# A change to a kernel

A Trainium2 kernel in Tile. Each change is traced through the code before it is run; then its result is given, and at the end why.

## The inputs

From the reference program:

~~~python
D_MODEL = 1024
BATCH = 1
SEQ = 512
DEPTH = 1
CHUNK = 64
EPS = 1e-6
POOL_WINDOWS = (2, 4, 8, 16)
POOL_WIDTH = D_MODEL
POOL_GROUP = POOL_WIDTH // len(POOL_WINDOWS)
LRU_WIDTH = D_MODEL
LRU_BLOCKS = 16
LRU_BLOCK = LRU_WIDTH // LRU_BLOCKS
CONV_WIDTH = 4
LRU_C = 8.0
SB_HEADS = 8
SB_HEAD_DIM = 128
SB_WIDTH = SB_HEADS * SB_HEAD_DIM
Q_BLOCK = 128
N_BRANCH = 3
IN_COLS = POOL_WIDTH + LRU_WIDTH + 3 * SB_WIDTH + N_BRANCH * D_MODEL
D_FF = ((8 * D_MODEL + 3 * 256 - 1) // (3 * 256)) * 256
DEPTH_2 = 2
HEAD_DIM = 64
MOBA_HEADS = 8
MOBA_BLOCK = 256
MOBA_TOPK = 3
MOBA_QCHUNK = 16
DIFF_HEADS = 4
DIFF_HEAD_DIM = 64
DIL_HEADS = 8
DIL_CONFIGS = ((128, 1), (512, 4), (2048, 16))
DIL_BLOCK = 128
MLA_HEADS = 4
MLA_Q_RANK = 256
MLA_KV_RANK = 128
MLA_NOPE_DIM = 128
MLA_ROPE_DIM = 64
MLA_V_DIM = 128
ROPE_THETA = 10000.0
REL_BUCKETS = 32
REL_MAX_DIST = 1024
N_BIAS_HEADS = MOBA_HEADS + DIFF_HEADS + DIL_HEADS
D_FF_2 = 2816
CONV_WIDTH_2 = 3
NEG = -1e30
def setup_inputs(seed=0):
    out = dict(first_inputs(seed))
    for name, value in second_inputs(seed + 1).items():
        if name != "x":
            out[name + "_2"] = value
    return out
def setup_inputs(seed=0):
    import zlib
    import numpy as np
    out = dict(_drawn_inputs(seed))
    spreads = {}
    factors = {'norm_mix': 3.035,
     'b_gate': 8.0,
     'b_rg': 8.0,
     'b_ig': 8.0,
     'q_norm': 8.0,
     'k_norm': 8.0,
     'norm_ffn': 3.776,
     'even_norm1_2': 4.173,
     'diff_subln_2': 5.131,
     'odd_norm1_2': 8.0,
     'mla_q_norm_2': 8.0,
     'mla_kv_norm_2': 8.0,
     'ffn_norm_2': 3.43,
     'ffn_conv_b_2': 4.972}
    for name, (base, spread) in spreads.items():
        noise = np.random.default_rng([zlib.crc32(name.encode()), seed]).standard_normal(out[name].shape)
        drawn = base * np.exp(spread * noise) if base else spread * noise
        out[name] = __import__('jax').numpy.asarray(drawn.astype(out[name].dtype))
    for name, factor in factors.items():
        out[name] = (out[name] * factor).astype(out[name].dtype)
    return out
~~~

## The kernel

This version passes the check below. Parts that the changes do not touch are left out, as marked.

~~~python
from contextlib import ExitStack
import numpy as np
import concourse.bass as bass
import concourse.tile as tile
from concourse import mybir
F32 = mybir.dt.float32
F32R = mybir.dt.float32r
BF16 = mybir.dt.bfloat16
AF = mybir.ActivationFunctionType
OP = mybir.AluOpType
PSUM = bass.MemoryType.PSUM
S = 512
# ... lines 13 to 16 left out
RL = 640
DMA_MAX = 2048
PARAMS = [
    ("norm_mix", 8), ("b_gate", 24), ("pool_scale", 8), ("conv_w", 32), ("conv_b", 8), ("b_rg", 8),
# ... lines 21 to 40 left out
class Unit:
    def __init__(self, key, xs, evac, mode="cm", share=None, c0=0):
        self.key, self.xs, self.evac, self.mode = key, xs, evac, mode
        self.share, self.c0 = share, c0
        self.w = None
        self.ps = None
# ... lines 47 to 51 left out
def col(w, k0, nk, c0, nc):
    return (w, k0, nk, c0, nc)
class Program:
    def __init__(self):
        self.steps = []
        self.keys = []
        self.begun = []
    def fn(self, f):
        self.steps.append(("fn", f))
    def load(self, u):
        if u.share is None:
            self.keys.append(u.key)
    def mm(self, u, ks):
        self.steps.append(("mm", u, list(ks)))
    def ev(self, u):
        self.steps.append(("ev", u))
    def dense(self, u, mid=()):
        self.load(u)
        self.mm(u, range(u.key[2]))
        for f in mid:
            self.fn(f)
        self.ev(u)
    def ready(self, u):
        if u.next == 0 and u not in self.begun:
            self.begun.append(u)
            self.load(u)
        self.steps.append(("ready", u))
    def rest(self, u):
        if u not in self.begun:
            self.load(u)
        self.steps.append(("rest", u))
        self.ev(u)
    def stagger(self, us, late=1):
        for u in us:
            self.load(u)
            self.mm(u, range(u.key[2] - late))
        for u in us:
            self.mm(u, range(u.key[2] - late, u.key[2]))
            self.ev(u)
def groups_of(keys):
    out = []
    for i, key in enumerate(keys):
        n = key[2] * key[4]
        if out and out[-1][1] + n <= DMA_MAX:
            out[-1][0].append(i)
            out[-1][1] += n
        else:
            out.append([[i], n])
    return out
class K:
    def __init__(self, tc, ctx, ap):
        self.tc, self.nc, self.ap = tc, tc.nc, ap
        self.T = {}
        self.n = 0
        self.ctx = ctx
    def pools(self):
# ... lines 108 to 115 stand in the diff
        ctx.enter_context(tc.manual_schedule())
    def slot(self, dt=F32):
        self.n += 1
        return self.slot_p.tile([128, 512], dt, tag="slot", name=f"slot{self.n}")
    def tiny(self):
        self.n += 1
        return self.tiny_p.tile([128, 4], F32, tag="tiny", name=f"tiny{self.n}")
    def psum(self):
        self.n += 1
        return self.ps_p.tile([128, 512], F32, tag="ps", name=f"ps{self.n}")
    def par(self, name, i):
        o = POFF[name] + i
        return self.par_t[:, o:o + 1]
    def tables(self):
        self.nc.scalar.preload_act_table_set("natural_log_exp_and_others")
    def plan(self, keys):
        self.keys = keys
        self.groups = groups_of(keys)
        self.offs = []
        o = 0
        for _, n in self.groups:
            self.offs.append(o)
            o += 128 * n
        self.where = {}
        for g, (idx, _) in enumerate(self.groups):
            c = 0
            for i in idx:
                self.where[i] = (g, c)
                c += keys[i][2] * keys[i][4]
        self.next_dma = 0
        self.next_split = 0
# ... lines 147 to 152 stand in the diff
            n = self.groups[g][1]
            t = self.raw_p.tile([128, DMA_MAX], F32, tag="raw", name=f"raw{g}")
            src = self.ap["w"][self.offs[g]:self.offs[g] + 128 * n].rearrange("(p n) -> p n", p=128)
            self.nc.sync.dma_start(out=t[:, :n], in_=src)
            self.raw[g] = t
# ... lines 158 to 164 stand in the diff
            n = self.keys[i][2] * self.keys[i][4]
            w = self.raw[g][:, c:c + n]
# ... lines 167 to 181 stand in the diff
        return (h[:, :nk * n].rearrange("p (k n) -> p k n", k=nk),
                lo[:, :nk * n].rearrange("p (k n) -> p k n", k=nk))
    def emit(self, prog):
        for st in prog.steps:
            if st[0] == "fn":
                st[1]()
            elif st[0] == "mm":
                self.emit_mm(st[1], st[2])
            elif st[0] == "ready":
                u, have = st[1], st[1].xs()
                k = u.next
                while k < u.key[2] and u.key[1] + k in have:
                    k += 1
                if k > u.next or u.w is None:
                    self.emit_mm(u, range(u.next, k))
                u.next = k
            elif st[0] == "rest":
                self.emit_mm(st[1], range(st[1].next, st[1].key[2]))
            else:
                st[1].evac(st[1].ps)
                st[1].ps = st[1].w = None
    def emit_mm(self, u, ks):
        nc = self.nc
        if u.w is None:
            if u.share is None:
                u.w = u.piece = self.take(u.key)
            else:
                u.w = u.share.piece
        wh, wl = u.w
        nk = u.key[2]
        xs = u.xs()
        if u.mode == "cm":
            if u.ps is None:
                u.ps = self.psum()
            for k in ks:
                xh, xl = xs[u.key[1] + k]
                for a, b, f in ((wh, xh, 0), (wh, xl, 1), (wl, xh, 2)):
                    nc.tensor.matmul(u.ps, a[:, k, u.c0:u.c0 + 128], b, start=(k == 0 and f == 0),
                                     stop=(k == nk - 1 and f == 2))
        else:
            first, last, hold = u.mode
            if first:
                hold.extend(self.psum() for _ in range(4))
            u.ps = hold
            for k in ks:
                xh, xl = xs[u.key[1] + k]
                for t in range(4):
                    tt = slice(128 * t, 128 * t + 128)
                    for a, b, f in ((xh, wh, 0), (xh, wl, 1), (xl, wh, 2)):
                        nc.tensor.matmul(hold[t], a[:, tt], b[:, k, :],
                                         start=(first and k == 0 and f == 0),
                                         stop=(last and k == nk - 1 and f == 2))
    def hl_flipped(self, src):
        nc = self.nc
        h, lo = self.slot(F32R), self.slot(F32R)
        nc.scalar.copy(tiled(h), flipped(src))
        nc.vector.tensor_tensor(tiled(lo), flipped(src), tiled(h.bitcast(F32)), op=OP.subtract)
        return h, lo
    def hl(self, src, scale=None):
        nc = self.nc
        h, lo = self.slot(F32R), self.slot(F32R)
        if scale is None:
            nc.scalar.copy(h, src)
            nc.vector.tensor_tensor(lo, src, h.bitcast(F32), op=OP.subtract)
        else:
            nc.scalar.activation(h, src, AF.Copy, scale=scale)
            nc.vector.scalar_tensor_tensor(lo, src, scale, h.bitcast(F32), op0=OP.mult, op1=OP.subtract)
        return h, lo
# ... lines 250 to 252 left out
    def norm_tile(self, x, g):
        nc = self.nc
        self.T["xg"].append(self.hl(x, g))
        sq = self.slot()
        nc.scalar.activation(sq, x, AF.Square)
        if self.T["acc"] is None:
# ... lines 259 to 262 left out
    def rsqrt(self, ps, out, n):
        self.nc.scalar.activation(out, ps, AF.Ln, scale=-1.0 / n, bias=self.eps[:out.shape[0]])
        self.nc.scalar.activation(out, out, AF.Exp, scale=-0.5)
        return out
    def norm_end(self, tok=False, n=1024, acc="acc", rs="rs"):
        nc = self.nc
        ps = self.psum()
        nc.tensor.matmul(ps, self.nones, self.T[acc], start=True, stop=True)
        self.T[rs] = self.rsqrt(ps, self.slot(), n)
        if tok:
            self.norm_tok(n, acc, rs)
        self.T[acc] = None
# ... lines 275 to 280 left out
    def norm_tok(self, n, acc, rs):
        nc = self.nc
        pt = self.psum()
# ... lines 284 to 290 left out
    def mul_rs(self, ps, rs="rs", c=None):
        o = self.slot()
        if c is None:
            self.nc.vector.tensor_tensor(o, ps, self.T[rs], op=OP.mult)
        else:
            self.nc.vector.scalar_tensor_tensor(o, ps, c, self.T[rs], op0=OP.mult, op1=OP.mult)
        return o
    def setup(self):
        nc, ap = self.nc, self.ap
        self.T["x"] = []
        for k in range(8):
            x = self.slot()
            nc.sync.dma_start(out=x, in_=ap["x"][128 * k:128 * k + 128, :])
            self.T["x"].append(x)
            if k == 0:
                self.par_t = self.const.tile([128, NPAR], F32, name="par_t")
                nc.scalar.dma_start(out=self.par_t, in_=ap["par"])
# ... lines 308 to 310 left out
        ct = self.const.tile([128, 640], F32, name="ct")
# ... lines 312 to 314 left out
        self.invpos = self.const.tile([128, 64], F32, name="invpos")
        nc.scalar.dma_start(out=self.invpos, in_=ap["con"][:, COFF["invpos"]:COFF["invpos"] + 64])
        self.eps = self.const.tile([128, 1], F32, name="eps")
        nc.vector.memset(self.eps, EPS)
        self.ident_b = self.const.tile([128, 128], BF16, name="ident_b")
        self.mask_b = self.const.tile([128, 128], BF16, name="mask_b")
        nc.gpsimd.tensor_copy(self.ident_b, self.ident)
        nc.gpsimd.tensor_copy(self.mask_b, msk)
    def small_params(self):
        nc = self.nc
        self.small = self.const.tile([128, 12], F32, name="small")
# ... lines 326 to 330 left out
        nc.scalar.activation(t, t, AF.Ln, bias=1.0)
# ... lines 332 to 334 left out
        nc.vector.tensor_scalar(sm[:, 8:9], self.par("q_norm", 0), 128.0 ** -0.5, None, op0=OP.mult)
        self.gates_w = {}
        for nm in ("w_rg", "w_ig"):
            ts = []
            for half in range(2):
                g = self.slot()
                nc.gpsimd.memset(g, 0.0)
                gv = g.rearrange("p (k c) -> p k c", k=4)
                src = self.ap[nm].rearrange("(k b) i j -> b i k j", b=2)
                for b in range(2):
                    nc.scalar.dma_start(out=gv[64 * b:64 * b + 64, :, 64 * b:64 * b + 64],
                                        in_=src[b, :, 4 * half:4 * half + 4, :])
                ts.append(gv)
            self.gates_w[nm] = ts
    def lru_conv(self, k):
        def f(ps):
            nc = self.nc
            u = self.mul_rs(ps)
            xc = self.slot()
            cw = lambda j: self.par("conv_w", 8 * j + k)
            nc.scalar.activation(xc, u, AF.Identity, scale=cw(3), bias=self.par("conv_b", k))
# ... lines 356 to 361 left out
    def lru_gates(self, k):
        nc = self.nc
        xc = self.T.pop(("xc", k))
        pr, pi = self.psum(), self.psum()
        nc.tensor.matmul(pr, self.gates_w["w_rg"][k // 4][:, k % 4, :], xc, start=True, stop=True)
        nc.tensor.matmul(pi, self.gates_w["w_ig"][k // 4][:, k % 4, :], xc, start=True, stop=True)
        t, i = self.slot(), self.slot()
        nc.scalar.activation(t, pr, AF.Sigmoid, bias=self.par("b_rg", k))
        nc.scalar.activation(i, pi, AF.Sigmoid, bias=self.par("b_ig", k))
        nc.scalar.activation(t, t, AF.Tanh, scale=self.small[:, k:k + 1])
        nc.gpsimd.tensor_tensor(i, i, xc, op=OP.mult)
        self.T["lru", k] = (t, i)
    def lru_q(self, k):
        nc = self.nc
        t, i = self.T["lru", k]
        q = self.slot()
        nc.vector.tensor_scalar(q, t, 1.0, None, op0=OP.add)
        nc.vector.reciprocal(q, q)
        nc.gpsimd.tensor_tensor(i, i, q, op=OP.mult)
        self.T["lru", k] = (t, i, q)
    def lru_sqrt(self, k):
        t = self.T["lru", k][0]
        self.nc.scalar.activation(t, t, AF.Sqrt)
    def lru_scan(self, k):
        nc = self.nc
        t, i, q = self.T.pop(("lru", k))
        nc.vector.scalar_tensor_tensor(i, t, 2.0, i, op0=OP.mult, op1=OP.mult)
        nc.vector.tensor_scalar(q, q, 2.0, -1.0, op0=OP.mult, op1=OP.add)
        h = self.slot()
        nc.vector.tensor_tensor_scan(h, q, i, 0.0, op0=OP.mult, op1=OP.add)
        self.T.setdefault("yl", {})[k] = self.hl(h)
    def pool_evac(self, k):
        def f(ps):
            nc = self.nc
            u = self.mul_rs(ps)
            w = 2 ** (k // 2 + 1)
            s, d = u, 1
            while d < w:
                n = self.slot()
                nc.vector.tensor_copy(n[:, :d], s[:, :d])
                nc.vector.tensor_tensor(n[:, d:], s[:, d:], s[:, :S - d], op=OP.add)
                s, d = n, 2 * d
            p = self.slot()
            nc.vector.scalar_tensor_tensor(p[:, w:], s[:, w:], 1.0 / w, u[:, w:],
                                           op0=OP.mult, op1=OP.subtract)
            g = k // 2
            nc.vector.tensor_tensor(p[:, :w], s[:, :w], self.invpos[:, 16 * g:16 * g + w], op=OP.mult)
            nc.vector.tensor_tensor(p[:, :w], p[:, :w], u[:, :w], op=OP.subtract)
            self.T.setdefault("pp", {})[k] = self.hl(p)
        return f
    def pool_mix_unit(self, g, j, first=None):
        def ev(ps):
# ... lines 414 to 424 stand in the diff
            nc = self.nc
            g = self.T.pop(("gate", br, d))
            nc.vector.tensor_tensor(g, ps, g, op=OP.mult)
            if ("m", d) in self.T:
                nc.gpsimd.tensor_tensor(g, g, self.T["m", d], op=OP.add)
            self.T["m", d] = g
            if then:
                then(d)
        return Unit(col(("w_branch", br), 0, 8, 128 * d, 128), lambda: self.T[y], ev)
    def tok_units(self, w, c0, name, xs, rs="rs", nk=8, step=2):
        hold = []
        us = []
        def ev(last):
            def f(ps):
                if not last:
                    return
                vs = []
                for t in range(4):
                    v = self.slot()
                    self.nc.scalar.activation(v, hold[t], AF.Copy, scale=self.T[rs + "t"][:, 2 * t:2 * t + 1])
                    vs.append(v)
                self.T[name] = vs
                hold.clear()
            return f
        for k in range(0, nk, step):
            last = k + step >= nk
            us.append(Unit(col(w, k, step, c0, 512), xs, ev(last), mode=(k == 0, last, hold)))
        return us
    def sb_unit(self, which, h):
        c0 = 2048 + (1024 if which == "k" else 0) + 128 * h
        def ev(ps):
            q = self.mul_rs(ps)
            sq = self.slot()
            self.nc.scalar.activation(sq, q, AF.Square)
            self.T[which, h] = (q, sq)
        return Unit(col("w_in", 0, 8, c0, 128), self.xg, ev)
    def sb_norm(self, which, h):
        nc = self.nc
        q, sq = self.T[which, h]
        ps = self.psum()
        nc.tensor.matmul(ps, self.nones, sq, start=True, stop=True)
        self.rsqrt(ps, sq, 128)
        g = self.small[:, 8:9] if which == "q" else self.par("k_norm", 0)
        nc.vector.scalar_tensor_tensor(q, q, g, sq, op0=OP.mult, op1=OP.mult)
        self.T[which, h] = q
    PART = {0: (0, 0), 1: (1, 0), 2: (2, 0), 3: (1, 384)}
    PARTN = (512, 512, 256)
    def sb_scores(self, h):
        nc = self.nc
        q, k = self.T.pop(("q", h)), self.T.pop(("k", h))
        z = [self.psum() for _ in range(3)]
# ... lines 476 to 483 left out
        for b in (2, 0, 1):
            n = self.PARTN[b]
            t = self.slot()
            nc.scalar.activation(t[:, :n], z[b][:, :n], AF.Abs)
            nc.scalar.activation(t[:, :n], t[:, :n], AF.Exp, scale=-1.0)
            nc.scalar.activation(t[:, :n], t[:, :n], AF.Ln, bias=1.0)
            nc.vector.scalar_tensor_tensor(t[:, :n], z[b][:, :n], 0.0, t[:, :n], op0=OP.max, op1=OP.add)
            sp.append(t)
        self.T["sb", h] = (z, [sp[1], sp[2], sp[0]])
    def sb_sums(self, h):
# ... lines 494 to 504 left out
        for b in (2, 1, 0):
            n = self.PARTN[b]
            t = self.slot()
            nc.scalar.activation(t[:, :n], z[b][:, :n], AF.Exp)
            w.append(t)
        self.T["sb", h] = [w[2], w[1], w[0]]
    def sb_out(self, h):
        nc = self.nc
        w = self.T.pop(("sb", h))
        ps = self.psum()
# ... lines 515 to 521 left out
    def bias_tile(self, src):
        b = self.slot()
        t, off = src
        self.nc.sync.dma_start(out=b, in_=bass.AP(tensor=t.tensor, offset=t.offset + off,
                                                  ap=[[1, 128], [1, 512]]))
        return b
    def scores(self, maps):
        nc = self.nc
        out = []
        ss = [[self.psum() for _ in range(3)] for _ in maps]
# ... lines 532 to 540 left out
        for (_, bias), s in zip(maps, ss):
            p = [self.slot() for _ in range(3)]
            mx, sm = self.tiny(), self.tiny()
            out.append((p, mx, sm))
        for i in (3, 2, 0, 1):
            b, c = self.QPART[i]
            n = 128 * (i + 1)
            for (_, bias), s, (p, mx, sm) in zip(maps, ss, out):
                nc.vector.tensor_tensor_reduce(p[b][:, c:c + n], s[b][:, c:c + n], bias[:, 512 - n:], 1.0,
# ... lines 550 to 552 left out
        for p, mx, sm in out:
            for i in (3, 2, 0, 1):
                b, c = self.QPART[i]
                n = 128 * (i + 1)
                nc.scalar.activation(p[b][:, c:c + n], p[b][:, c:c + n], AF.Exp, bias=mx[:, i:i + 1],
                                     accum_out=sm[:, i:i + 1])
        return [(p, sm) for p, mx, sm in out]
    def normalise(self, p, sm, mix=None):
        nc = self.nc
        nc.vector.reciprocal(sm, sm)
        if mix is not None:
            nc.vector.tensor_scalar(sm, sm, self.nlam, None, op0=OP.mult)
        for i in (3, 2, 0, 1):
            b, c = self.QPART[i]
            n = 128 * (i + 1)
            if mix is None:
                nc.vector.tensor_scalar(p[b][:, c:c + n], p[b][:, c:c + n], sm[:, i:i + 1], None, op0=OP.mult)
            else:
                nc.vector.scalar_tensor_tensor(mix[b][:, c:c + n], p[b][:, c:c + n], sm[:, i:i + 1],
                                               mix[b][:, c:c + n], op0=OP.mult, op1=OP.add)
    def transposed(self, p):
        nc = self.nc
        out = [None] * 3
        for b in (0, 1, 2):
            ps = self.psum()
# ... lines 578 to 586 left out
            t = self.slot()
            if b == 1:
                nc.vector.tensor_copy(t[:, :n], ps[:, :n])
            else:
                nc.scalar.copy(t[:, :n], ps[:, :n])
            out[b] = t
        return out
    def value_unit(self, w, c0, name):
        def ev(ps):
            self.T[name] = self.mul_rs(ps)
        return Unit(col(w, 0, 8, c0, 128), self.xg, ev)
    def value_tokens(self, name):
        nc = self.nc
        v = self.T[name]
        ps = self.psum()
        for t in range(4):
            nc.tensor.transpose(ps[:, 128 * t:128 * t + 128], v[:, 128 * t:128 * t + 128], self.ident)
        o = self.slot()
        nc.scalar.copy(o, ps)
        self.T[name] = [o[:, 128 * t:128 * t + 128] for t in range(4)]
    def weighted(self, outs):
        for j in range(4):
            b, c = self.PART[j]
            n = S - 128 * j
            for pt, v, ps in outs:
                self.nc.tensor.matmul(ps[:, 128 * j:], v[j], pt[b][:, c:c + n], start=(j == 0), stop=(j == 3))
    def pair64(self, qn, kn, vn, bias_of, out, a):
        T = self.T
        def sc():
            q, k = T.pop((qn, a)), T.pop((kn, a))
            T[out, "p", a] = self.scores([([(q[r:r + 64], k[r:r + 64])], self.bias_tile(bias_of(2 * a + r // 64)))
                                          for r in (0, 64)])
        def no():
            for p, sm in T[out, "p", a]:
                self.normalise(p, sm)
        def tr():
            T[out, "p", a] = [self.transposed(p) for p, _ in T[out, "p", a]]
        def pv():
            ps = self.psum()
            v = T.pop((vn, a))
            self.weighted([(pt, [x[:, r:r + 64] for x in v], ps[r:r + 64])
                           for r, pt in zip((0, 64), T.pop((out, "p", a)))])
            T.setdefault(out, {})[a] = self.hl_flipped(ps)
        return dict(s=sc, n=no, t=tr, v=pv, need=[(vn, a)])
    def attention(self, prog, items, units, tail):
        n = len(items)
        fin = None
        done = set()
# ... lines 635 to 640 stand in the diff
                    prog.dense(x[0])
# ... lines 642 to 651 stand in the diff
                prog.fn(lambda nm=nm: self.value_tokens(nm))
        for it in range(n + 1):
            us = list(units[it]) if it < len(units) else []
# ... lines 655 to 662 stand in the diff
            if prev:
                prog.fn(prev["t"])
# ... lines 665 to 677 stand in the diff
            prog.fn(fin)
    def out_units(self, w, ys, g, names):
        us = []
        for d in range(8):
            def ev(ps, d=d):
                x = self.T["x"][d]
                self.nc.vector.tensor_tensor(x, ps, x, op=OP.add)
                if d == 0:
                    self.norm_begin()
                self.norm_tile(x, self.par(*g(d)))
            us.append(Unit(col(w, 0, 8, 128 * d, 128), lambda: self.T[ys], ev))
        return us
    def ffn(self, prog, w_gate, w_up, g0, u0, gate_ev, w_down, last, mid=()):
        for c in range(3):
            k0 = 8 * c
            n = min(8, 22 - k0)
            for f in range(k0, k0 + n):
                def gev(ps, f=f):
                    gate_ev(f, ps)
                def uev(ps, f=f):
                    t = self.T.pop(("gate", f))
                    self.nc.vector.tensor_tensor(t, ps, t, op=OP.mult)
                    self.T.setdefault("act", {})[f] = self.hl(t)
                prog.dense(Unit(col(w_gate, 0, 8, g0 + 128 * f, 128), self.xg, gev), mid if f == 0 else [])
                prog.dense(Unit(col(w_up, 0, 8, u0 + 128 * f, 128), self.xg, uev))
            us = []
            for d in range(8):
                def dev(ps, d=d, c=c):
                    x = self.T["x"][d]
                    self.nc.vector.tensor_tensor(x, ps, x, op=OP.add)
                    if c == 2:
                        last(d)
                us.append(Unit(col(w_down, k0, n, 128 * d, 128), lambda: self.T["act"], dev))
            prog.stagger(us[:2])
            for u in us[2:]:
                prog.dense(u)
            def drop(k0=k0, n=n):
                for f in range(k0, k0 + n):
                    self.T["act"].pop(f)
            prog.fn(drop)
    def silu_gate(self, f, ps):
        nc = self.nc
        t = self.mul_rs(ps)
        nc.scalar.activation(t, t, AF.Silu)
        nc.gpsimd.tensor_tensor(t, t, self.T["rs"], op=OP.mult)
        self.T["gate", f] = t
    def gelu_gate(self, layer):
        def ev(f, ps):
            nc = self.nc
            g = self.mul_rs(ps)
            a = self.slot()
            cw = lambda j: self.par("ffn_conv_w_2", 66 * layer + 22 * j + f)
            nc.scalar.activation(a, g, AF.Identity, scale=cw(2), bias=self.par("ffn_conv_b_2", 22 * layer + f))
            for j in (1, 0):
                s = 2 - j
                nc.vector.scalar_tensor_tensor(a[:, s:], g[:, :S - s], cw(j), a[:, s:], op0=OP.mult, op1=OP.add)
            nc.scalar.activation(a, a, AF.Gelu)
            nc.gpsimd.tensor_tensor(a, a, self.T["rs"], op=OP.mult)
            self.T["gate", f] = a
        return ev
    def next_norm(self, name, off=0):
        def last(d):
            if d == 0:
                self.norm_begin()
            self.norm_tile(self.T["x"][d], self.par(name, off + d))
        return last
    def first(self, prog):
        T, nc = self.T, self.nc
        def begin():
            self.norm_begin()
            for k in range(8):
                self.norm_tile(T["x"][k], self.par("norm_mix", k))
            T["x"] = None
        def begin_rs():
# ... lines 752 to 762 stand in the diff
            mix.append(self.pool_mix_unit(g, 0))
            mix.append(self.pool_mix_unit(g, 1, mix[-1]))
        for k in range(8):
            prog.dense(pool[k])
            if k < 4:
# ... lines 768 to 784 stand in the diff
            at(1, lambda k=k: self.lru_sqrt(k))
            at(2 + k, lambda k=k: self.lru_scan(k))
            at(2 + k, lambda k=k: self.lru_gates(4 + k))
# ... lines 788 to 802 stand in the diff
        for half in range(2):
            for u in self.tok_units("w_in", 4096 + 512 * half, ("v", half), self.xg):
                prog.dense(u)
        def norms(which, h):
# ... lines 807 to 813 stand in the diff
        prog.fn(norms("q", 0))
        prog.dense(q[1])
        prog.fn(norms("k", 0))
        prog.dense(k[1])
        prog.fn(norms("q", 1))
        for h in range(8):
            prog.fn(lambda h=h: self.sb_scores(h))
            prog.dense(q[h + 2] if h < 6 else g2[2 * (h - 6)])
            if h < 7:
                prog.fn(norms("k", h + 1))
            prog.fn(lambda h=h: self.sb_sums(h))
            prog.dense(k[h + 2] if h < 6 else g2[2 * (h - 6) + 1])
            if h < 6:
                prog.fn(norms("q", h + 2))
            prog.fn(lambda h=h: self.sb_out(h))
        def reload():
            T.pop(("v", 0)), T.pop(("v", 1))
            T["x"] = []
            for kk in range(8):
                x = self.slot()
                nc.sync.dma_start(out=x, in_=self.ap["x"][128 * kk:128 * kk + 128, :])
                T["x"].append(x)
        def split_m(d):
# ... lines 837 to 843 stand in the diff
        prog.fn(lambda: T.pop("ys"))
        prog.fn(reload)
        us = self.out_units("w_out", "mg", lambda d: ("norm_ffn", d), None)
        prog.stagger(us[:2])
        for u in us[2:]:
            prog.dense(u)
# ... lines 850 to 875 stand in the diff
            nc.vector.tensor_reduce(e[:, m:m + 1], lp[:, 2 * m], mybir.AxisListType.X, OP.add)
        nc.scalar.activation(e[:, 0:2], e[:, 0:2], AF.Exp)
        nc.vector.tensor_tensor(e[:, 2:3], e[:, 1:2], e[:, 0:1], op=OP.subtract)
        nc.vector.tensor_scalar(e[:, 2:3], e[:, 2:3], -0.2, None, op0=OP.add)
        self.nlam = e[:, 2:3]
        nc.vector.tensor_scalar(e[:, 3:4], self.par("diff_subln_2", 0), 0.8, None, op0=OP.mult)
        self.subln = e[:, 3:4]
    def chan_unit(self, w, c0, name):
        def ev(ps):
            self.T[name] = self.mul_rs(ps)
        return Unit(col(w, 0, 8, c0, 128), self.xg, ev)
    def query_unit(self, w, c0, name, c):
        def ev(ps):
            o = self.slot()
            self.nc.vector.scalar_tensor_tensor(flipped(o), tiled(ps), c, tiled(self.T["rs"]),
                                                op0=OP.mult, op1=OP.mult)
            self.T[name] = o
        return Unit(col(w, 0, 8, c0, 128), self.xg, ev)
    def even(self, prog):
        T, nc = self.T, self.nc
        w = "even_w_in"
        groups = []
        for i in range(4):
            groups.append([self.query_unit(w, 128 * i, ("qa", i), 0.125),
                           self.chan_unit(w, 512 + 128 * i, ("ka", i)),
                           (self.value_unit(w, 1024 + 128 * i, ("va", i)), ("va", i))])
        for i in range(4):
            groups.append([self.query_unit(w, 1536 + 128 * i, ("qd", i), 0.125),
                           self.chan_unit(w, 2048 + 128 * i, ("kd", i)),
                           (self.value_unit(w, 2560 + 128 * i, ("vd", i)), ("vd", i))])
        prog.dense(groups[0][0], [self.norm_rs])
        prog.dense(groups[0][1])
        prog.dense(groups[0][2][0])
        prog.dense(groups[1][0])
        prog.fn(lambda: self.value_tokens(("va", 0)))
        prog.dense(groups[1][1])
        flat = [u for g in groups for u in g][5:]
        units = [flat[0:3], flat[3:6], flat[6:9], flat[9:12], flat[12:15], flat[15:17], flat[17:19]]
        items = [self.pair64("qa", "ka", "va", lambda h: (self.R[0], RL * h), "o", a) for a in range(4)]
        def diff(h):
            def s():
                b = self.bias_tile((self.R[0], RL * (8 + h)))
                q, k = T.pop(("qd", h)), T.pop(("kd", h))
                T["dp", h] = self.scores([([(q[r:r + 64], k[r:r + 64])], b) for r in (0, 64)])
            def n():
                (p0, s0), (p1, s1) = T["dp", h]
                self.normalise(p0, s0)
                self.normalise(p1, s1, mix=p0)
                T["dp", h] = p0
            def t():
                T["dp", h] = self.transposed(T["dp", h])
            def v():
                ps = self.psum()
                self.weighted([(T.pop(("dp", h)), T.pop(("vd", h)), ps)])
                o, sq = self.slot(), self.slot()
                nc.vector.tensor_copy(tiled(o), flipped(ps))
                nc.scalar.activation(sq, o, AF.Square)
                T["do"] = (o, sq)
            def f():
                o, sq = T.pop("do")
                ps = self.psum()
                nc.tensor.matmul(ps, self.nones, sq, start=True, stop=True)
                self.rsqrt(ps, sq, 128)
                nc.vector.scalar_tensor_tensor(o, o, self.subln, sq, op0=OP.mult, op1=OP.mult)
                T["o"][4 + h] = self.hl(o)
            return dict(s=s, n=n, t=t, v=v, f=f)
        items += [diff(h) for h in range(4)]
        self.finish_mixer(prog, "even_w_out", 0, items, units)
# ... lines 944 to 950 stand in the diff
        prog.fn(lambda: T.pop("o"))
    def odd(self, prog):
        T, nc = self.T, self.nc
        sc = 192.0 ** -0.5
        w = "odd_w_in"
        def low_unit(c0, name, i, g):
            def ev(ps):
                c = self.mul_rs(ps)
                T.setdefault(name, []).append(self.hl(c, self.par(g, i)))
                sq = self.slot()
                nc.scalar.activation(sq, c, AF.Square)
                if i:
                    nc.gpsimd.tensor_tensor(sq, sq, T[name + "acc"], op=OP.add)
                T[name + "acc"] = sq
            return Unit(col(w, 0, 8, c0, 128), self.xg, ev)
        def rope(x):
            ps = self.psum()
            nc.tensor.matmul(ps, self.perm, x, start=True, stop=True)
            r = self.slot()
            nc.vector.tensor_tensor(r, ps, T["sin"], op=OP.mult)
            nc.gpsimd.tensor_tensor(x, x, T["cos"], op=OP.mult)
            nc.gpsimd.tensor_tensor(x, x, r, op=OP.add)
            return x
        def kr_ev(ps):
            T["kr"] = self.mul_rs(ps)
            for nm in ("cos", "sin"):
                T[nm] = self.slot()
                nc.sync.dma_start(out=T[nm], in_=self.ap["con"][:, COFF[nm]:COFF[nm] + 512])
            T["causal"] = self.slot()
            nc.sync.dma_start(out=T["causal"], in_=self.ap["con"][:, COFF["causal"]:COFF["causal"] + 512])
        g = []
        for i in range(4):
            g.append([self.query_unit(w, 128 * i, ("qc", i), 0.125),
                      self.chan_unit(w, 512 + 128 * i, ("kc", i)),
                      (self.value_unit(w, 1024 + 128 * i, ("vc", i)), ("vc", i))])
        def uq(b, first):
            def ev(ps):
                T["uq", b] = self.mul_rs(ps, "rsq", sc)
            return Unit(col("uq", 0, 2, 384 * UQ[b][0], 384), lambda: T["cq"], ev, share=first, c0=128 * UQ[b][1])
        def uk(h, first):
            def ev(ps):
                T["uk", h] = self.mul_rs(ps, "rskv")
            return Unit(col("ukv", 0, 1, 0, 512), lambda: T["ckv"], ev, share=first, c0=128 * h)
# ... lines 994 to 1017 left out
        prog.fn(lambda: [T.pop(x) for x in ("cq", "ckv", "cos", "sin")])
        def mla(a):
            def s():
                T["mp", a] = self.scores([([(T.pop(("uq", 2 * a + e)), T.pop(("uk", 2 * a + e))),
# ... lines 1022 to 1028 left out
            def v():
                for e, pt in enumerate(T.pop(("mp", a))):
                    h = 2 * a + e
                    ps = self.psum()
# ... lines 1033 to 1035 left out
        items = [mla(a) for a in range(2)]
        items += [self.pair64("qc", "kc", "vc", lambda h: (self.R[1], RL * h), "o", a) for a in range(4)]
        flat = [u for x in g for u in x][1:]
        units = [flat[0:2], flat[2:4], flat[4:6], flat[6:8], flat[8:10], flat[10:11]]
        self.finish_mixer(prog, "odd_w_out", 1, items, units)
        prog.fn(lambda: [T.pop(x) for x in ("vm", "causal", "kr", ("uq", 4), ("uq", 5))])
    def second(self, prog):
        T, nc = self.T, self.nc
# ... lines 1044 to 1047 left out
        def fin(d):
            x = T["x"][d]
            sq = self.slot()
# ... lines 1051 to 1056 left out
        def end():
            self.norm_end()
            for d in range(8):
                x = T["x"][d]
                nc.vector.scalar_tensor_tensor(x, x, self.par("final_norm_2", d), T["rs"],
# ... lines 1062 to 1064 left out
def build(tc, ap):
    with ExitStack() as ctx:
        k = K(tc, ctx, ap)
        prog = Program()
# ... lines 1069 to 1071 left out
        k.plan(prog.keys)
        k.emit(prog)
def all_keys():
    k = K.__new__(K)
    k.T, k.n, k.nc, k.ap = {}, 0, None, None
    prog = Program()
    k.first(prog)
    k.second(prog)
    return prog.keys
# ... lines 1081 to 1101 left out
def stream(a):
    w = weights(a)
    keys = all_keys()
    out = []
    for idx, _ in groups_of(keys):
        parts = []
        for i in idx:
            name, k0, nk, c0, nc = keys[i]
            m = w[name][128 * k0:128 * (k0 + nk), c0:c0 + nc].reshape(nk, 128, nc)
            parts.append(m.transpose(1, 0, 2).reshape(128, nk * nc))
        out.append(np.concatenate(parts, axis=1).reshape(-1))
# ... lines 1113 to 1118 left out
def constants():
# ... lines 1120 to 1139 left out
    oh = np.zeros((2, 33, RL), np.float32)
    b = bucket(d)
    for a in range(2):
        oh[a, b, np.arange(RL)] = d >= 0
    oh[0, 32] = np.where(d >= 0, 0.0, NEG)
    mult = (d <= 128).astype(int) + (d % 4 == 0) + (d % 16 == 0)
    mult = np.where(d >= 0, mult, 0)
    oh[1, 32] = np.where(mult > 0, np.log(np.maximum(mult, 1)), NEG)
    return c, oh
def arrays_of(inputs):
    a = {n: np.asarray(v) for n, v in inputs.items()}
    par = np.concatenate([a[n].reshape(c, 128) for n, c in PARAMS]).T
    con, oh = constants()
    return {
        "w": stream(a), "x": np.ascontiguousarray(a["x"][0].T), "par": np.ascontiguousarray(par),
        "con": con, "oh": oh, "w_rg": np.ascontiguousarray(a["w_rg"][0]),
        "w_ig": np.ascontiguousarray(a["w_ig"][0]), "rel_bias": a["rel_bias_2"],
        "diff_lambda": np.ascontiguousarray(a["diff_lambda_2"][0]),
    }
def kernel(**inputs):
# ... lines 1160 to 1163 left out
    for name, v in arrays_of(inputs).items():
# ... lines 1165 to 1171 left out
~~~

## The check

Each version is built for the chip and then run in the instruction-level simulator with its race detector on. The run must end, and the outputs must be finite and agree with the reference within bounds. A version can fail by a data race, a semaphore race, a deadlock, NaN or inf, wrong values, a read of memory that it has not written, or a refusal by the build. The simulator fills memory that was never written with NaN and refuses most reads of bytes that still belong to an earlier tile. Tile gives a tile its slot at its first write; tiles of one tag take their slots in the order in which the code first writes them, while other ready work may be reordered; a deadlock over slots is found when the kernel is built. The race detector takes semaphore waits and drains, with what follows from them, as order. Queue order serves between TensorE's matmuls and transposes, except in the row-tile case below; on another engine it does not order a compute instruction's write after an earlier compute instruction's read, whatever the distance. It also counts as data races, when nothing orders them, two engines on one PSUM bank and 32-partition quadrant, reads included; two matmuls from different row tiles of one tiling mode into one bank and quadrant; and two Pool instructions in which different Q7 cores both read or both write the same 16 partitions, the cores being counted from each operand's start partition. A wait on an engine's compute instruction covers its earlier compute instructions. Most reads of SBUF or PSUM bytes last written under another tensor's name are refused, padding included.

## Change 1, to the kernel above

~~~diff
--- before.py
+++ after.py
@@ -108,8 +108,8 @@
         tc, ctx = self.tc, self.ctx
         self.const = ctx.enter_context(tc.tile_pool(name="const", bufs=1))
         self.raw_p = ctx.enter_context(tc.tile_pool(name="raw", bufs=3))
-        self.wh_p = ctx.enter_context(tc.tile_pool(name="wh", bufs=5))
-        self.slot_p = ctx.enter_context(tc.tile_pool(name="slot", bufs=66))
+        self.wh_p = ctx.enter_context(tc.tile_pool(name="wh", bufs=6))
+        self.slot_p = ctx.enter_context(tc.tile_pool(name="slot", bufs=65))
         self.tiny_p = ctx.enter_context(tc.tile_pool(name="tiny", bufs=16))
         self.dram_p = ctx.enter_context(tc.tile_pool(name="scr", bufs=1, space=bass.MemoryType.DRAM))
         self.ps_p = ctx.enter_context(tc.tile_pool(name="ps", bufs=8, space=PSUM))
@@ -147,6 +147,7 @@
         self.next_piece = 0
         self.raw = {}
         self.split = {}
+        self.low = []
     def issue_dma(self, upto):
         while self.next_dma < min(upto + 1, len(self.groups)):
             g = self.next_dma
@@ -158,7 +159,8 @@
             self.next_dma += 1
     def issue_split(self, upto):
         nc = self.nc
-        while self.next_split < min(upto + 1, len(self.keys)):
+        upto = min(upto, len(self.keys) - 1)
+        while self.next_split <= upto:
             i = self.next_split
             g, c = self.where[i]
             self.issue_dma(g)
@@ -167,15 +169,18 @@
             h = self.wh_p.tile([128, 1024], F32R, tag="wh", name=f"wh{i}")
             lo = self.wh_p.tile([128, 1024], F32R, tag="wl", name=f"wl{i}")
             nc.scalar.copy(h[:, :n], w)
-            nc.vector.tensor_tensor(lo[:, :n], w, h[:, :n].bitcast(F32), op=OP.subtract)
             self.split[i] = (h, lo)
+            self.low.append((lo[:, :n], w, h[:, :n].bitcast(F32), g if self.groups[g][0][-1] == i else None))
             self.next_split += 1
-            if self.groups[g][0][-1] == i:
+        while len(self.low) > (1 if upto < len(self.keys) - 1 else 0):
+            lo, w, h, g = self.low.pop(0)
+            nc.vector.tensor_tensor(lo, w, h, op=OP.subtract)
+            if g is not None:
                 self.issue_dma(g + 3)
     def take(self, key):
         i = self.next_piece
         assert self.keys[i] == key, (self.keys[i], key)
-        self.issue_split(i + 3)
+        self.issue_split(i + 4)
         self.next_piece += 1
         h, lo = self.split.pop(i)
         nk, n = key[2], key[4]
@@ -414,11 +419,14 @@
             self.T.setdefault("yp", {})[2 * g + j] = self.hl(ps, self.par("pool_scale", 2 * g + j))
         return Unit(col(("w_pool", g), 0, 2, 0, 256),
                     lambda: [self.T["pp"][2 * g], self.T["pp"][2 * g + 1]], ev, share=first, c0=128 * j)
-    def gate_unit(self, br, d):
+    def gate_sigmoid(self, br, d):
+        t = self.T["gate", br, d]
+        self.nc.scalar.activation(t, t, AF.Sigmoid, bias=self.par("b_gate", 8 * br + d))
+    def gate_unit(self, br, d, later=False):
         def ev(ps):
-            t = self.mul_rs(ps)
-            self.nc.scalar.activation(t, t, AF.Sigmoid, bias=self.par("b_gate", 8 * br + d))
-            self.T["gate", br, d] = t
+            self.T["gate", br, d] = self.mul_rs(ps)
+            if not later:
+                self.gate_sigmoid(br, d)
         return Unit(col("w_in", 0, 8, 5120 + 1024 * br + 128 * d, 128), self.xg, ev)
     def branch_unit(self, br, d, y, then=None):
         def ev(ps):
@@ -635,6 +643,7 @@
         def unit(us):
             if us:
                 x = us.pop(0)
+                flush()
                 if isinstance(x, Unit):
                     prog.dense(x)
                 elif isinstance(x, tuple):
@@ -642,10 +651,13 @@
                     pend.append(x[1])
                 else:
                     prog.fn(x)
+            elif fresh:
+                prog.ready(fresh.pop(0))
             else:
                 for u in tail:
                     prog.ready(u)
         pend = []
+        fresh = list(tail)
         def flush():
             while pend:
                 nm = pend.pop(0)
@@ -655,8 +667,8 @@
             prev = items[it - 1] if it else None
             if it < n:
                 prog.fn(items[it]["s"])
+            flush()
             unit(us)
-            flush()
             if fin:
                 prog.fn(fin)
                 fin = None
@@ -665,13 +677,11 @@
             unit(us)
             if it < n:
                 prog.fn(items[it]["n"])
-            flush()
             if prev:
                 prog.fn(prev["v"])
                 fin = prev.get("f")
             while us:
                 unit(us)
-        flush()
         for u in tail:
             prog.ready(u)
         if fin:
@@ -752,11 +762,14 @@
             self.tables()
             self.norm_end(tok=True)
             self.small_params()
+            self.rel_load()
         prog.fn(self.setup)
         prog.fn(begin)
         for k in range(8):
             prog.dense(Unit(col("w_in", 0, 8, 1024 + 128 * k, 128), self.xg, self.lru_conv(k)),
                        [begin_rs] if k == 0 else [])
+            if k == 3:
+                prog.fn(self.rel)
         pool = [Unit(col("w_in", 0, 8, 128 * k, 128), self.xg, self.pool_evac(k)) for k in range(8)]
         mix = []
         for g in range(4):
@@ -768,17 +781,15 @@
                 prog.fn(lambda k=k: self.lru_gates(k))
             if 1 <= k < 5:
                 prog.fn(lambda k=k: self.lru_q(k - 1))
-            if k >= 3 and k % 2:
-                g = (k - 3) // 2
+            if k >= 4 and k % 2 == 0:
+                g = (k - 4) // 2
                 prog.dense(mix[2 * g])
                 prog.dense(mix[2 * g + 1])
-        merge0 = []
+        merge0 = [self.gate_unit(0, 0), mix[4], mix[5], self.gate_unit(0, 1), mix[6], mix[7], self.gate_unit(0, 2)]
         for d in range(8):
-            merge0.append(self.gate_unit(0, d))
             merge0.append(self.branch_unit(0, d, "yp"))
-        prog.dense(merge0[0])
-        prog.dense(mix[6])
-        prog.dense(mix[7])
+            if d < 5:
+                merge0.append(self.gate_unit(0, d + 3))
         fns = {}
         at = lambda i, f: fns.setdefault(i, []).append(f)
         for k in range(4):
@@ -788,15 +799,13 @@
             at(5 + k, lambda k=k: self.lru_q(4 + k))
             at(10, lambda k=k: self.lru_sqrt(4 + k))
             at(11 + k, lambda k=k: self.lru_scan(4 + k))
-        at(0, lambda: T.pop("pp"))
-        for i, u in enumerate(merge0[1:]):
+        at(6, lambda: T.pop("pp"))
+        for i, u in enumerate(merge0):
             prog.dense(u)
             for f in fns.get(i, []):
                 prog.fn(f)
         prog.fn(lambda: (T.pop("yp"), self.gates_w.clear()))
         for d in range(8):
-            if d == 1:
-                prog.fn(self.rel)
             prog.dense(self.gate_unit(1, d))
             prog.dense(self.branch_unit(1, d, "yl"))
         prog.fn(lambda: T.pop("yl"))
@@ -807,7 +816,7 @@
             return lambda: self.sb_norm(which, h)
         q = [self.sb_unit("q", h) for h in range(8)]
         k = [self.sb_unit("k", h) for h in range(8)]
-        g2 = [self.gate_unit(2, d) for d in range(8)]
+        g2 = [self.gate_unit(2, d, later=(d < 4)) for d in range(8)]
         prog.fn(self.tables)
         prog.dense(q[0])
         prog.dense(k[0])
@@ -837,7 +846,7 @@
             T.setdefault("mg", {})[d] = self.hl(T.pop(("m", d)))
         b2 = [self.branch_unit(2, d, "ys", split_m) for d in range(8)]
         for d in range(4, 8):
-            prog.dense(g2[d])
+            prog.dense(g2[d], [lambda d=d: self.gate_sigmoid(2, d - 4)])
         prog.fn(lambda: T.pop("xg"))
         for d in range(8):
             prog.dense(b2[d])
@@ -850,26 +859,34 @@
         prog.fn(lambda: T.pop("mg"))
         self.ffn(prog, "w_ffn_gate", "w_ffn_up", 0, 0, self.silu_gate, "w_ffn_down",
                  self.next_norm("even_norm1_2"), [self.norm_rs])
+    def rel_load(self):
+        nc = self.nc
+        self.rb = self.const.tile([33, 20], F32, name="rb")
+        nc.sync.dma_start(out=self.rb[0:32], in_=self.ap["rel_bias"])
+        nc.vector.memset(self.rb[32:33], 1.0)
+        self.oh = {}
+        for a in range(2):
+            for c0 in (0, 320):
+                self.oh[a, c0] = self.slot()
+                nc.sync.dma_start(out=self.oh[a, c0][:33, :320], in_=self.ap["oh"][a, :, c0:c0 + 320])
+        self.lp = self.slot()[:, :256].rearrange("p (a d) -> p a d", a=4)
+        src = self.ap["diff_lambda"]
+        nc.sync.dma_start(out=self.lp, in_=bass.AP(tensor=src.tensor, offset=src.offset,
+                                                   ap=[[0, 128], [64, 4], [1, 64]]))
     def rel(self):
         nc = self.nc
-        rb = self.const.tile([33, 20], F32, name="rb")
-        nc.sync.dma_start(out=rb[0:32], in_=self.ap["rel_bias"])
-        nc.vector.memset(rb[32:33], 1.0)
         self.R = []
         for a, (h0, h1) in enumerate(((0, 12), (12, 20))):
             n = h1 - h0
             r = self.dram_p.tile([n, RL], F32, name=f"relr{a}")
             for c0 in (0, 320):
-                oh, t, ps = self.slot(), self.slot(), self.psum()
-                nc.sync.dma_start(out=oh[:33, :320], in_=self.ap["oh"][a, :, c0:c0 + 320])
-                nc.tensor.matmul(ps[:n, :320], rb[:, h0:h1], oh[:33, :320], start=True, stop=True)
-                nc.vector.tensor_copy(t[:n, :320], ps[:n, :320])
+                t, ps = self.slot(), self.psum()
+                nc.tensor.matmul(ps[:n, :320], self.rb[:, h0:h1], self.oh.pop((a, c0))[:33, :320],
+                                 start=True, stop=True)
+                nc.scalar.copy(t[:n, :320], ps[:n, :320])
                 nc.sync.dma_start(out=r[:, c0:c0 + 320], in_=t[:n, :320])
             self.R.append(r)
-        lp = self.slot()[:, :256].rearrange("p (a d) -> p a d", a=4)
-        src = self.ap["diff_lambda"]
-        nc.sync.dma_start(out=lp, in_=bass.AP(tensor=src.tensor, offset=src.offset,
-                                                ap=[[0, 128], [64, 4], [1, 64]]))
+        lp = self.lp
         e = self.const.tile([128, 4], F32, name="lam")
         for m in range(2):
             nc.vector.tensor_tensor(lp[:, 2 * m], lp[:, 2 * m], lp[:, 2 * m + 1], op=OP.mult)
@@ -944,7 +961,7 @@
     def finish_mixer(self, prog, w, layer, items, units):
         T = self.T
         us = self.out_units(w, "o", lambda d: ("ffn_norm_2", 8 * layer + d), None)
-        self.attention(prog, items, units, us[:2])
+        self.attention(prog, items, units, us[:4])
         prog.fn(lambda: T.pop("xg"))
         for u in us:
             prog.rest(u)
~~~

### Trace

**Step 1. Diff in order.**
- Pools: `wh_p` goes 5 to 6 (tags `wh` and `wl`), `slot_p` 66 to 65.
- `plan` adds `self.low`.
- `issue_split` clamps `upto` and defers each `lo` subtract by one piece. `take` looks ahead `i + 4`, not `i + 3`.
- `gate_sigmoid` is split out; `later` gates delay it.
- `attention`: `flush()` moves, and `fresh` starts tail units one at a time.
- `first`: `rel_load` runs in `begin_rs`, `rel` after the fourth LRU unit, and pool mixing and `merge0` are reordered.
- Gates `g2[0..3]` get their sigmoid during `g2[4..7]`.
- `rel` reads `self.rb`, `self.oh`, `self.lp`; its PSUM copy goes to the Scalar engine.
- `finish_mixer` passes `us[:4]` as tail, not `us[:2]`.

**Step 2. Space.**
- `wh` plus `wl` is 6 x 2 x 4096 = 49152 bytes, `slot` is 65 x 2048 = 133120, `raw` is 3 x 8192 = 24576. Sum 206848.
- The Trainium skill's SBUF page gives about 208 KiB usable on trn2, leaving about 6,000 bytes for constants and `tiny`.
- Visible constants: `ct` 2560, `invpos` 256, `ident_b` and `mask_b` 512, some small tiles, and `par_t`, whose NPAR lies in left-out lines. The total cannot be formed exactly; no excess is shown.

**Step 3. Is a `lo` read before its subtract?**
- `take(i)` calls `issue_split(i + 4)`. On the first trip it copies pieces 0 to 4 and runs subtracts until one entry is left, so `lo` 0 to 3 are written and `lo` 4 waits.
- `take(1)` copies 5 and subtracts 4. In the middle, piece i was subtracted at latest in `take(i - 3)`.
- At the end `upto` clamps to `len(self.keys) - 1` and the loop drains to 0.
- `take` returns only written halves. The raw tile of group g is replaced by `issue_dma(g + 3)`, emitted after the subtract of that group's last piece, so the reader comes first.

**Step 4. `rel_load` and `rel`.**
- Who writes `rb`? The DMA fills rows 0 to 31 and the memset row 32, both in `begin_rs`, before `rel` at k = 3. A start at partition 32 was used for this memset before too, and is a single-output write in one quadrant.
- `self.oh` is filled for all four `(a, c0)`, rows 0 to 32 and 320 columns; the matmul reads `[:33, :320]`, the same bytes. `lp` is 256 columns, all written by its DMA.
- `nc.scalar.copy` reading PSUM into SBUF is legal on that engine. `self.R` is written well before `bias_tile` in `even`.

**Step 5. `first` order.**
- At k = 4 come mix 0 and 1, which need `pp` 0 and 1; at k = 6 come mix 2 and 3, which need `pp` 2 and 3. Mix 4 to 7 come after all eight pool units.
- `merge0` is gate0, mix4, mix5, gate1, mix6, mix7, gate2, branch0, gate3, and so on to branch7: 20 entries. `T.pop("pp")` runs after index 6, past mix7 at 5. Branch 0 at 7 finds all of `yp`. Gate d precedes branch d throughout.
- The largest index in `fns` is 14, below 20.

**Step 6. Late sigmoids.**
- `g2[0..3]` are emitted at h = 6 and 7, leaving `T["gate", 2, 0..3]` unsigmoided. `prog.dense(g2[d], [...gate_sigmoid(2, d - 4)])` for d = 4 to 7 covers 0 to 3, and `b2` follows. Each gate gets exactly one sigmoid.

**Step 7. `flush` in `attention`.**
- A value unit appends its name; the next non-empty `unit` flushes, or the flush after the following `s` does. In `odd`, `vc` 3 runs at it = 5, item 5's `v` at it = 6, after that flush. Values are ready in token form.

**Step 8. Do four early tail units fit in six weight slots?**
- In `even` there are 8 items, and `units` has 7 lists, so at it = 7 and it = 8 `us` is empty. Two `unit(us)` calls are visible per trip, so `fresh` yields tails 0 and 1 at it = 7, and tails 2 and 3 at it = 8.
- Let tail 0's piece be i0. First call at it = 7: `emit_mm` takes i0 and `issue_split(i0 + 4)` leaves i0 to i0+4 live. Key `o` holds 0 to 4 by then, so tail 0 runs k = 0 to 4 and stays open.
- Second call: `take(i0 + 1)` copies i0+5. Live pieces are i0 to i0+5, which is six: every slot is in use.
- it = 8, first call, before item 7's `t` and `v`: `take(i0 + 2)` emits `nc.scalar.copy(h[:, :n], w)` for i0+6. That tile needs the slot of i0.
- Who frees i0? Its last matmul reads `wh` at k = 7, which needs `T["o"][7]`. This is made by item 7's `f`, whose `v` and `f` are emitted later. The visible final `ready` runs before `prog.fn(fin)`, so k = 7 is issued only in `prog.rest(u)`.

**Step 9. Does the blocked copy stop that chain?**
- Item 7's `transposed` uses `nc.scalar.copy` for blocks 0 and 2, its `v` uses a Square activation, and `f` uses `rsqrt` and the copy in `self.hl(o)`, all on the Scalar engine and all coded after the copy of i0+6.
- Under `tc.manual_schedule()`, taken as keeping the written order, the copy waits for i0's release, i0's release waits for tail 0's k = 7, and that waits for Scalar work queued behind the copy. The Trainium skill's PSUM page calls the ScalarE queue strict FIFO, so nothing later can pass it.
- The old arithmetic closed: two tails with look-ahead 3 needed i0 to i0+4, five pieces in five slots. The new need is i0 to i0+7, eight in six.
- The one escape would be a scheduler that holds back the copy and lets later ready Scalar work go first; the name of the call argues against that.

**Step 10. Does `odd` meet the same?**
- It has 6 items and `units[5]` has one entry, so tail 0 starts at the second call of it = 5, tails 1 and 2 at it = 6, before item 5's `v`. Taking tail 2 again asks for a seventh piece while tail 0 lacks the heads of pair 3. The same cycle follows.

**Step 11. PSUM in the tail.**
- Tails hold up to four banks; `transposed`, `v` and `f` draw one tile at a time. At it = 7 the six score banks come before tail 0's first matmul and are drained by the reduces. Eight banks suffice.

**Step 12. Weighing.**
Steps 3 to 7 and 11 show no fault, and step 2 leaves a narrow space margin with unseen constants. The fault met first is the cycle of steps 8 and 9: a seventh weight piece copied while six are live, with the oldest waiting on Scalar work behind that copy. It does not depend on timing if the written order holds. The forecast is a slot deadlock, found at build.

Verdict before the run: it deadlocks (chance of passing: 10 in 100).

### Result

The version deadlocked.

~~~text
DeadlockException: Deadlock detected!
Tile wh198_8326 (needed by I-8328, InstTensorCopy from kernel.py::171) is waiting for a slot of tag 'wh' of pool 'wh' (bufs=6); all of that tag's slots are held by wh192_7916, wh193_7975, wh194_8070, wh195_8131, wh196_8233, wh197_8283.
Tile raw102_8482 (needed by I-8483, InstDMACopy from kernel.py::157) is waiting for a slot of tag 'raw' of pool 'raw' (bufs=3); all of that tag's slots are held by raw100_8237, raw101_8330, raw99_8074.
If the tiles on a line above must be live at the same time, raise bufs= for their tag or give some of them another tag.
  line 1185, in kernel: with tile.TileContext(nc) as tc:
~~~

## Trying a fix

Step 8 found it, with i0 = 192: wh198 is i0+6, while wh192 to wh197 fill bufs=6. A repair can stop look-ahead at i0+5 while a tail is open. Capping it in `take` keeps four tails in both mixers and costs no SBUF.

~~~diff
--- before.py
+++ after.py
@@ -149,4 +149,5 @@
         self.split = {}
         self.low = []
+        self.hold = None
     def issue_dma(self, upto):
         while self.next_dma < min(upto + 1, len(self.groups)):
@@ -181,5 +182,5 @@
         i = self.next_piece
         assert self.keys[i] == key, (self.keys[i], key)
-        self.issue_split(i + 4)
+        self.issue_split(i + 4 if self.hold is None else min(i + 4, self.hold + 5))
         self.next_piece += 1
         h, lo = self.split.pop(i)
@@ -198,4 +199,6 @@
                 while k < u.key[2] and u.key[1] + k in have:
                     k += 1
+                if u.w is None and self.hold is None:
+                    self.hold = self.next_piece
                 if k > u.next or u.w is None:
                     self.emit_mm(u, range(u.next, k))
@@ -203,4 +206,5 @@
             elif st[0] == "rest":
                 self.emit_mm(st[1], range(st[1].next, st[1].key[2]))
+                self.hold = None
             else:
                 st[1].evac(st[1].ps)
~~~

Tail 3 takes i0+3, and the cap leaves i0 to i0+5 in six slots. Only the low half of i0+5 may be pending, and no tail reads it. The first new take, i0+4 in the fifth `rest`, follows the closing matmuls of all four tails, so i0+6 to i0+8 find slots. Four PSUM banks stay held and four rotate. The open risk is the 65 `slot` tiles later in `odd` and the unseen constants. Chance of passing: 83 in 100.

The patched version passed the check.

The run confirms that the capped look-ahead removes the slot cycle in `even` and leaves none in `odd`, and that 65 `slot` tiles and the unseen constants fit; the patched version was not run on a chip. The patch removes the fault and keeps four early tails. It gives up prefetch: tail 2 looks three pieces ahead and tail 3 two, so the fifth `rest` splits three pieces at once.

## Why change 1 failed

The deciding rule is that a copy into a seventh piece can never start when each of the six live pieces is released only after work that stands behind that copy in the order of its own engine, here the Scalar work of item 7. It comes from the code and the message. Before the change, two tails with look-ahead 3 kept five pieces live in five slots, which protected these lines.

On a chip. The build stops while the instructions are being ordered, so no program exists and nothing reaches a chip.

The trace in hindsight. Steps 8 and 9 decided it. Counting loads, `first` makes 100 pieces in the mixer and 68 in the feed-forward part, and `even` adds 24, so i0 is 192.

Step 9 took `tc.manual_schedule()` as keeping the written order; the deadlock bears that out for this copy. Step 2's open sum, which rested on an unseen NPAR, is settled by the patched version, whose pools are the same. Step 10's cycle in `odd` was not run, since the build stopped in `even`; the patched version keeps the same unit order there, with the look-ahead capped.

To carry over. When a change starts more units that stay open across later work, or deepens their prefetch, count the open pieces plus the look-ahead against `bufs` at each take, and, where they exceed it, check whether the work that frees a slot itself stands behind the waiting copy on its engine, or waits for work that does. Later work on another engine that needs nothing from behind the copy can still free the slot.
